# A change to a kernel

A Trainium2 kernel in Tile. Each change is traced through the code before it is run; then its result is given, and at the end why.

## The inputs

From the reference program:

~~~python
D_MODEL = 2048
BATCH = 1
SEQ = 256
DEPTH = 1
PLE_DIM = 256
R_HEADS = 16
R_HEAD = 64
R_WIDTH = R_HEADS * R_HEAD
DECAY_LORA = 64
AAA_LORA = 64
GATE_LORA = 160
R_GN_EPS = 64e-5
RWKV_COLS = 3 * R_WIDTH + DECAY_LORA + AAA_LORA + GATE_LORA
M_HEADS = 8
M_QK = 64
M_V = 128
M_WIDTH = M_HEADS * M_V
CONV_K = 4
CHUNK = 128
M_NORM_EPS = 1e-6
MLSTM_COLS = 2 * M_HEADS * M_QK + 2 * M_WIDTH + 2 * M_HEADS
GATE_COLS = 2 * D_MODEL
IN_COLS = RWKV_COLS + MLSTM_COLS + GATE_COLS
N_GROUPS = 4
EXPERTS_PER_GROUP = 8
N_EXPERTS = N_GROUPS * EXPERTS_PER_GROUP
TOP_K = 2
D_EXPERT = 512
MOE_BLOCK = 128
LN_EPS = 1e-5
ALPHA = (2 * DEPTH) ** 0.25
BETA = (8 * DEPTH) ** -0.25
kernel_name = 'hybrid_rwkv7_mlstm_hmoe_block'
F32 = jnp.float32
~~~

The reference program's inputs, by name, type and shape:

~~~text
x: float32 [1, 256, 2048]
p: float32 [1, 1, 256, 256]
w_in: float32 [1, 2048, 10544]
mu_shift: float32 [1, 3360]
w0: float32 [1, 1024]
w_w2: float32 [1, 64, 1024]
a0: float32 [1, 1024]
w_a2: float32 [1, 64, 1024]
w_g2: float32 [1, 160, 1024]
k_k: float32 [1, 1024]
k_a: float32 [1, 1024]
r_k: float32 [1, 16, 64]
lnx_w: float32 [1, 1024]
lnx_b: float32 [1, 1024]
conv_w: float32 [1, 4, 1024]
conv_b: float32 [1, 1024]
i_bias: float32 [1, 8]
f_bias: float32 [1, 8]
mh_w: float32 [1, 1024]
b_gate: float32 [1, 4096]
w_br: float32 [1, 1024, 2048]
w_bm: float32 [1, 1024, 2048]
w_out: float32 [1, 2048, 2048]
ln1_w: float32 [1, 2048]
ln1_b: float32 [1, 2048]
w_rg: float32 [1, 2048, 4]
b_rg: float32 [1, 4]
w_re: float32 [1, 2048, 32]
b_re: float32 [1, 32]
w_gate: float32 [1, 32, 2048, 512]
w_up: float32 [1, 32, 2048, 512]
w_down: float32 [1, 32, 512, 2048]
w_pg: float32 [1, 2048, 2048]
w_ple: float32 [1, 256, 2048]
ln2_w: float32 [1, 2048]
ln2_b: float32 [1, 2048]
~~~

## The kernel

This version passes the check below. Parts that the changes do not touch are left out, as marked.

~~~python
import math
from contextlib import ExitStack, nullcontext
import numpy as np
import concourse.bass as bass
import concourse.tile as tile
from concourse import mybir
from concourse._compat import with_exitstack
FT = mybir.dt.float32
FR = mybir.dt.float32r
I32 = mybir.dt.int32
AF = mybir.ActivationFunctionType
OP = mybir.AluOpType
AX = mybir.AxisListType
ENG = mybir.EngineType
D = 2048
T = 256
NE = 32
ALPHA = 2.0 ** 0.25
CDEC = math.exp(-0.5)
_VEC = {}
_n = 0
for _name, _w in (("mu_r", 8), ("mu_k", 8), ("mu_v", 8), ("mu_l", 3), ("w0", 8), ("a0", 8), ("k_k", 8),
                  ("k_a", 8), ("r_k", 8), ("lnx_w", 8), ("lnx_b", 8), ("cw0", 8), ("cw1", 8), ("cw2", 8),
                  ("cw3", 8), ("conv_b", 8), ("mh_w", 8), ("b_gate", 32)):
    _VEC[_name] = _n
    _n += _w
NVEC = _n
_CST = {}
_n = 0
for _name, _w in (("ident", 128), ("tris", 128), ("tri", 128), ("blk", 128), ("ones", 128),
                  ("io32", 32), ("eye32", 32), ("eye64", 64), ("nm1", 64), ("nm1t", 64), ("lv", 320),
                  ("row4", 2), ("tile", 1)):
    _CST[_name] = _n
    _n += _w
NCST = _n
def _constants():
    c = np.zeros((128, NCST), np.float32)
    p = np.arange(128)[:, None]
    j = np.arange(128)[None, :]
    def put(name, a):
        c[:, _CST[name]:_CST[name] + a.shape[1]] = a
    put("ident", p == j)
    put("tri", p <= j)
    put("tris", p < j)
    put("blk", (p // 64) == (j // 64))
    put("ones", np.ones((128, 128)))
    i = p % 64
    k = np.arange(64)[None, :]
    put("eye64", i == k)
    put("nm1", -1.0 * ((i % 2 == 1) & (k == i - 1)))
    put("nm1t", -1.0 * ((k % 2 == 1) & (i == k - 1)))
    put("lv", np.concatenate([((i // b) % 2 == 1) & (k // b == i // b - 1) for b in (2, 4, 8, 16, 32)], 1))
    put("eye32", p % 32 == np.arange(32)[None, :])
    put("io32", np.broadcast_to(np.arange(32) - 1.0e4, (128, 32)))
    put("row4", 4 * (p + 128 * np.arange(2)[None, :]) - 4096)
    put("tile", p // 32 + 4096)
    return c
def _selectors():
    s = np.zeros((8, 8, 128), np.float32)
    for h in range(8):
        s[h, h, :] = 1.0
    return s.reshape(8, 1024)
PG_AT = (-1, 8, 10, 12, 14, 16, 18, 20, 22, 24)
NPG = 206
AHEAD = 4
SKIP_TO = 24
PLE_K = (6, 8, 8, 8)
LN2_POOL = (0, 2, 4, 6)
LAST_N = 2
HOOK_GU, HOOK_LN, HOOK_IT = (-10, -5, 1, 7), 12, 17
Y_M1, Y_TG = (0, 1), (0, 1)
Y_PRO = (1, 1, 1, 2, 1, 1, 2, 2, 1, 1, 1, 1, 1, 2, 1, 2)
def _carve(t, off, *dims, p0=0, p1=128):
    n = int(np.prod(dims))
    ap = t[p0:p1, off:off + n]
    if len(dims) > 1:
        names = "abcde"[:len(dims)]
        ap = ap.rearrange("p (%s) -> p %s" % (" ".join(names), " ".join(names)),
                          **{m: d for m, d in zip(names, dims)})
    return ap
@with_exitstack
def hybrid_block(ctx: ExitStack, tc: tile.TileContext, xt, xp, vec, cst, sel8, rows, ln1c, pt, w_lora, w_rkv, w_qk,
                 w_mv, w_o, w_gt, lw, lg1, w_br, w_bm, w_out, ifb, w_rt, b_rt, w_gate, w_up, w_down, w_pg, out,
                 dbg=None):
    nc = tc.nc
    pe, act, dve, pool, sp = nc.tensor, nc.scalar, nc.vector, nc.gpsimd, nc.sync
    mm = pe.matmul
    sb = ctx.enter_context(tc.tile_pool(name="sb", bufs=1))
    ps = ctx.enter_context(tc.tile_pool(name="ps", bufs=1, space=bass.MemoryType.PSUM))
    ctx.enter_context(tc.manual_schedule())
    def dump(name, ap):
        if dbg is not None and name in dbg:
            sp.dma_start(dbg[name], ap)
    def bank2():
        return ps.tile([128, 2, 512], FT, name="dps", tag="d", bufs=2)
    def bank():
        return ps.tile([128, 512], FT, name="mps", tag="m", bufs=4)
    def big(i, dt=FT):
        return sb.tile([128, 4096], dt, name=f"B{i}", tag=f"B{i}")
    B = [big(i, FR if i in (2, 7, 8, 9) else FT) for i in range(12)]
    M = sb.tile([128, 1024], FT, name="M")
    C = sb.tile([128, NCST], FT, name="C")
    V = sb.tile([128, NVEC], FT, name="V")
    V1 = sb.tile([128, 35], FT, name="V1")
    sm = sb.tile([128, 160], FT, name="sm")
    def passing(dt=FT):
        return sb.tile([128, 1280], dt, name="R", tag="R")
    R0 = passing()
    def cst_(name, w=None, o=0):
        return C[:, _CST[name] + o:_CST[name] + o + (w or 128)]
    def v_(name, i):
        return V[:, _VEC[name] + i:_VEC[name] + i + 1]
    ident = cst_("ident")
    bdmask = cst_("tris", 256).bitcast(I32)
    xh = _carve(B[8], 0, 16, 256)
    xl = _carve(B[9], 0, 16, 256)
    wraw = [_carve(B[6], 1024 * i, 2, 512) for i in range(4)]
    wh = [_carve(B[7], 512 * i, 512) for i in range(4)]
    wl = [_carve(B[7], 2048 + 512 * i, 512) for i in range(4)]
    xraw = _carve(B[3], 0, 16, 256)
    eps_r = sm[:, 0:1]
    eps_m = sm[:, 1:2]
    eps_l = sm[:, 2:3]
    one_c = sm[:, 3:4]
    dve.memset(eps_r, 64e-5)
    dve.memset(eps_m, 1e-6)
    dve.memset(eps_l, 1e-5)
    dve.memset(one_c, 1.0)
    lwt = _carve(M, 0, 512)
    lg1t = _carve(M, 512, 256, p1=32)
    zl = _carve(M, 768, 256)
    zg0 = _carve(R0, 0, 256)
    zg1 = _carve(R0, 256, 256, p1=32)
    units = []
    loads, subs, between, at_step = [], [], {}, {}
    state = {"dma": 0, "split": 0, "sub": 0, "ps": None}
    def unit(kind, srcs, nk, ncol, mv, evac):
        u = len(units)
        units.append((kind, nk, ncol, mv, evac))
        for k in range(0, nk, 2):
            loads.append([s[:, k:k + 2, :] for s in srcs])
            subs.extend([(u, k, len(loads) - 1), (u, k + 1, len(loads) - 1)])
    def issue(n):
        while state["dma"] < min(n, len(loads)):
            i = state["dma"]
            o = 0
            for s in loads[i]:
                w = s.shape[-1]
                sp.dma_start(wraw[i % 4][:, :, o:o + w], s)
                o += w
            state["dma"] += 1
            if i in between:
                between[i]()
    def split(n):
        while state["split"] < min(n, len(subs)):
            i = state["split"]
            u, k, d = subs[i]
            ncol = units[u][2]
            src, h = wraw[d % 4][:, k % 2, :ncol], wh[i % 4][:, :ncol]
            act.activation(h, src, AF.Copy)
            dve.tensor_tensor(wl[i % 4][:, :ncol], src, h.bitcast(FT), op=OP.subtract)
            if k % 2 == 1:
                issue(d + 5)
            state["split"] += 1
    mixers, evacs = [], []
    clock = {"wait": 0}
    def empty(n=1, every=False):
        while n and evacs:
            try:
                next(evacs[0])
                n -= 1
            except StopIteration:
                evacs.pop(0)
        assert n or not evacs or not every
    def advance():
        empty()
        if not mixers:
            return
        if clock["wait"] > 0:
            clock["wait"] -= 1
            return
        while mixers:
            try:
                n = next(mixers[0])
            except StopIteration:
                mixers.pop(0)
                continue
            if n:
                clock["wait"] = n - 1
                return
    def drain():
        empty(100, True)
        while mixers:
            try:
                next(mixers[0])
            except StopIteration:
                mixers.pop(0)
    def run(hi):
        i = state["sub"]
# ... lines 200 to 245 left out
    Q = _carve(F1, 1548, 2, 256)
    Kp = _carve(F1, 2060, 2, 256)
    PR = _carve(K1, 0, 2, 2, 2, 128)
# ... lines 249 to 252 left out
    QK = _carve(K1, 3072, 2, 256)
# ... lines 254 to 257 left out
    BA = _carve(K2, 0, 2, 4, 4, 128)
    TG = _carve(K0, 0, 2, 4, 2, 64)
# ... lines 260 to 267 left out
    free = {"zr": -1, "zv": -1, "Q": -1, "o": -1, "y": -1}
    def shift_mix(dst, src, mu, omu):
        act.activation(dst, src, AF.Identity, bias=0.0, scale=omu)
        dve.scalar_tensor_tensor(dst[:, 1:], src[:, :255], mu, dst[:, 1:], op0=OP.mult, op1=OP.add)
    def chunk_of(p_, c):
        return p_[:, c // 2, (c % 2) * 256:(c % 2) * 256 + 256]
    def vm(name, i):
        return v_(name, i), V1[:, _VEC[name] + i:_VEC[name] + i + 1]
    def evac_lora(p_):
        mu, omu = vm("mu_l", 0)
        shift_mix(zl, chunk_of(p_, 0), mu, omu)
        mu, omu = vm("mu_l", 1)
        shift_mix(zg0, chunk_of(p_, 1), mu, omu)
        mu, omu = vm("mu_l", 2)
        shift_mix(zg1, chunk_of(p_, 2)[:32], mu[:32], omu[:32])
        act.activation(igfg, chunk_of(p_, 2), AF.Copy)
        yield
        act.activation(zl[:64], zl[:64], AF.Tanh)
        act.activation(zg0, zg0, AF.Sigmoid)
        act.activation(zg1, zg1, AF.Sigmoid)
    def evac_rk(g):
        def f(p_):
            while free["zr"] < g - 1:
                yield
            for c in range(2):
                shift_mix(zr[:, c], chunk_of(p_, c), *vm("mu_r", 2 * g + c))
                yield
                shift_mix(zk[:, c], chunk_of(p_, 2 + c), *vm("mu_k", 2 * g + c))
                yield
            if g:
                mixers.append(rwkv(g))
        return f
    def evac_v(g):
        def f(p_):
            while free["zv"] < g - 1:
                yield
            for c in range(4):
                shift_mix(zv[:, c // 2, c % 2], chunk_of(p_, c), *vm("mu_v", 2 * g + c))
                yield
            if g == 0:
                mixers.append(rwkv(0))
        return f
    def pairs(out_, lhsT, rhs):
        for i in range(2):
            r = slice(64 * i, 64 * i + 64)
            mm(out_[r], lhsT[r], rhs[r], start=True, stop=True)
    def rwkv(g):
# ... lines 315 to 318 left out
        yield Y_PRO[0]
        pw, pa, pg = bank(), bank(), bank()
        for c in range(2):
            o = slice(c * 256, c * 256 + 256)
            w = slice(c * 128, c * 128 + 128)
            w2 = slice(256 + c * 128, 384 + c * 128)
            mm(pw[:, o], lwt[:64, w], zl[:64], start=True, stop=True)
            mm(pa[:, o], lwt[64:, w], zl[64:], start=True, stop=True)
            mm(pg[:, o], lwt[:, w2], zg0, start=True, stop=False)
            mm(pg[:, o], lg1t[:, w], zg1, start=False, stop=True)
        for c in range(2):
            act.activation(cs[:, 2 * c:2 * c + 2, 1:], pw[:, c * 256:c * 256 + 256].rearrange(
                "p (t n) -> p t n", t=2), AF.Sigmoid, bias=v_("w0", 2 * g + c))
        yield Y_PRO[1]
# ... lines 333 to 355 left out
        for c in range(2):
            act.activation(kp[:, c], aa[:, c], AF.Identity, bias=V1[:, 27 + 2 * g + c:28 + 2 * g + c],
                           scale=v_("k_a", 2 * g + c))
        yield Y_PRO[7]
# ... lines 360 to 385 left out
        for tb in range(2):
# ... lines 387 to 400 left out
        for tb in range(2):
# ... lines 402 to 425 left out
        for q in range(2):
            dve.tensor_tensor(m1f[:, q::2, :], pA[q][:, :256].rearrange("p (a n) -> p a n", n=64),
                              cst_("nm1", 64)[:, None, :].to_broadcast([128, 4, 64]), op=OP.mult)
        dve.tensor_tensor(tgf[:, :, 0, :], m1f, bc8(cst_("eye64", 64)), op=OP.add)
        for i in range(2):
            r = slice(64 * i, 64 * i + 64)
            aef = BA[r, :, :, 2, r].rearrange("p s h n -> p (s h) n")
            dve.tensor_tensor(tgf[r, :, 1, :], aef, bc8(cst_("nm1t", 64)[r]), op=OP.mult)
        dve.tensor_tensor(tgf[:, :, 1, :], tgf[:, :, 1, :], bc8(cst_("eye64", 64)), op=OP.add)
        yield 2
        for lv in range(5):
# ... lines 437 to 456 left out
        for tb in range(2):
# ... lines 458 to 465 left out
        for tb in range(2):
# ... lines 467 to 522 left out
        py = bank()
# ... lines 524 to 538 left out
    def norm(ys, tb):
        n = len(ys)
        for q, y in enumerate(ys):
            m = mean[:, tb, q::n]
            dve.tensor_reduce(m, y, axis=AX.X, op=OP.add)
            dve.tensor_scalar(m, m, -1.0 / 64, None, op0=OP.mult)
            dve.tensor_tensor(yN[:, tb, q::n], y, m[:, :, None].to_broadcast([128, 4 // n, 64]), op=OP.add)
        act.activation(ysq[:, tb], yN[:, tb], AF.Square)
        dve.tensor_reduce(rstd[:, tb], ysq[:, tb], axis=AX.X, op=OP.add)
        act.activation(rstd[:, tb], rstd[:, tb], AF.Sqrt, scale=1.0 / 64, bias=eps_r)
        dve.reciprocal(rstd[:, tb], rstd[:, tb])
        dve.tensor_tensor(yN[:, tb], yN[:, tb], rstd[:, tb, :, None].to_broadcast([128, 4, 64]), op=OP.mult)
# ... lines 551 to 578 left out
        def f(p_):
            while free["zr"] < 3:
                yield
            for c in range(4):
                src, d, i = chunk_of(p_, c), dst[:, c], 4 * w + c
                act.activation(d, src, AF.Identity, scale=v_("cw3", i), bias=v_("conv_b", i))
                for j in range(1, 4):
                    dve.scalar_tensor_tensor(d[:, j:], src[:, :256 - j], v_("cw%d" % (3 - j), i), d[:, j:],
                                             op0=OP.mult, op1=OP.add)
                yield
            act.activation(sgq, dst, AF.Sigmoid)
            dve.scalar_tensor_tensor(dst, dst, 1.0 if w == 0 else 0.125, sgq, op0=OP.mult, op1=OP.mult)
        return f
    def evac_mv(w):
        def f(p_):
            while free["Q"] < 3:
                yield
            for tb in range(2):
                act.activation(vm_[:, tb, 4 * w:4 * w + 4, :128], p_[:, tb].rearrange("p (h n) -> p h n", h=4),
                               AF.Copy)
                yield
            if w == 0:
                pool.memset(vm_[:, :, :, 128:129], 1.0)
            else:
                mixers.append(mlstm())
        return f
    def evac_o(w):
        def f(p_):
            for b in range(2):
                act.activation(so[:, 4 * w + 2 * b:4 * w + 2 * b + 2].rearrange("p c t -> p (c t)"), p_[:, b],
                               AF.Sigmoid)
                yield
            free["o"] = w
        return f
# ... lines 613 to 619 left out
        for tb in range(2):
            pe.transpose(pc[:, tb * 128:tb * 128 + 128], igfg[:, tb * 128:tb * 128 + 128], ident)
        for tb in range(2):
# ... lines 623 to 644 left out
        for tb in range(2):
# ... lines 646 to 650 left out
        for tb in range(2):
# ... lines 652 to 657 left out
        held = {}
        def scores(h):
            c, n = h // 2, slice(64 * (h % 2), 64 * (h % 2) + 64)
            e = ew[h % 2]
            p0 = bank()
            held[h] = [p0]
            mm(p0[:, 256:], sel[:, h, :], Mrow, start=True, stop=True)
            mm(p0[:, :256], kT[n, c, :128], qT[n, c, :], start=True, stop=True)
            dve.tensor_scalar(e[:, :256], p0[:, 256:], gcol[:, 0, h:h + 1], 0.0, op0=OP.add, op1=OP.min)
            dve.tensor_scalar(e[:, 256:], p0[:, 384:], gcol[:, 1, h:h + 1], 0.0, op0=OP.add, op1=OP.min)
            act.activation(e, e, AF.Exp)
        def scores_late(h):
            c, n = h // 2, slice(64 * (h % 2), 64 * (h % 2) + 64)
            held[h].append(bank())
            mm(held[h][1][:, :128], kT[n, c, 128:], qT[n, c, 128:], start=True, stop=True)
        def finish(h):
            e = ew[h % 2]
            p0, p1 = held[h]
            ed = e.rearrange("p (a b) -> p a b", b=128)
            dve.tensor_tensor(ed[:, ::2, :], ed[:, ::2, :], cst_("tri")[:, None, :].to_broadcast([128, 2, 128]),
                              op=OP.mult)
            dve.tensor_tensor(e[:, :256], e[:, :256], p0[:, :256], op=OP.mult)
            dve.tensor_tensor(e[:, 256:], e[:, 256:], p1[:, :128], op=OP.mult)
        def values(h):
            e = ew[h % 2]
            pn = held[h][1][:, 128:386]
            mm(pn[:, :129], e[:, :128], vm_[:, 0, h, :], start=True, stop=True)
            mm(pn[:, 129:], e[:, 128:256], vm_[:, 0, h, :], start=True, stop=False)
            mm(pn[:, 129:], e[:, 256:], vm_[:, 1, h, :], start=False, stop=True)
            pn2 = pn.rearrange("p (s n) -> p s n", s=2)
            dve.scalar_tensor_tensor(den[:, :, None], pn2[:, :, 128:129], -1.0, mcol[:, :, h:h + 1], op0=OP.mult,
                                     op1=OP.max)
            dve.tensor_tensor(den[:, :, None], den[:, :, None], pn2[:, :, 128:129], op=OP.max)
            dve.reciprocal(den, den)
        def copy_out(h):
            pn2 = held.pop(h)[1][:, 128:386].rearrange("p (s n) -> p s n", s=2)
            for tb in range(2):
                act.activation(hN[:, tb, h, :], pn2[:, tb, :128], AF.Copy, scale=den[:, tb:tb + 1])
        def spread(h):
            for tb in range(2):
                dve.bn_stats(hst, hN[:, tb, h, :])
                dve.bn_aggr(hmv[:, tb, h], hst)
# ... lines 700 to 745 left out
    def evac_gate(u):
        def f(p_):
            for c in range(4):
                i = 4 * u + c
                act.activation(gates[i // 16][:, i % 16], chunk_of(p_, c), AF.Sigmoid, bias=v_("b_gate", i))
                yield
        return f
    fl = lambda a: a.rearrange("p c t -> p (c t)")
    ym, mix, xa = [], [], []
    def evac_br(u):
        def f(p_):
            for b in range(2):
                gt = fl(gates[0][:, 4 * u + 2 * b:4 * u + 2 * b + 2])
                dve.tensor_tensor(gt, gt, p_[:, b], op=OP.mult)
                yield
        return f
# ... lines 762 to 778 left out
    def evac_out(u):
        def f(p_):
            x1, xres = xa
            for tb in range(2):
                o = slice(512 * u, 512 * u + 512)
                dve.scalar_tensor_tensor(x1[:, tb, o], xres[:, tb, o], ALPHA, p_[:, tb], op0=OP.mult,
                                         op1=OP.add)
                dve.bn_stats(stats[:, tb, u], x1[:, tb, o])
                yield
        return f
    wg_ = [None] * 12
    def place(i):
        if wg_[i] is None:
            wg_[i] = big(i)
        return wg_[i]
    def expert(e):
        return 8 * (e % 4) + e // 4
    QS = (2, 1, 0, 3)
    gus = [(e, q) for e in range(NE) for q in QS]
    gu_free = [0, 1, 2, 3]
    gu_at, gu_place = {}, {}
    def load_gu(n=8, x=None):
        while n and gu_free and len(gu_at) < len(gus):
            n -= 1
            e, q = gus[len(gu_at)]
            gu_place[e, q] = gu_free.pop(0)
            w = gu_at[e, q] = place(gu_place[e, q])
            for j, src in enumerate((w_gate, w_up)):
                if x is None:
                    s = src[expert(e)].rearrange("(p k) f -> p (k f)", k=16)
                else:
                    s = src[bass.ds(x, 1)].rearrange("e (p k) f -> p (e k f)", k=16)
                sp.dma_start(w[:, j * 2048:j * 2048 + 2048], s[:, q * 2048:q * 2048 + 2048])
    ring = []
    for e in range(NE):
        ring += [("pg", PG_AT.index(e - 1), 0)] if e - 1 in PG_AT else []
        ring += [("dn", e, 0), ("dn", e, 1)]
    loaded, last_place = [0], []
    def item(*key):
        if key == ("dn", NE - 1, 1):
            return place(last_place[0])
        return place((10, 5, 6, 7)[ring.index(key) % 4])
    def load_items(n, used=lambda e: nullcontext()):
        for kind, e, q in ring[loaded[0]:loaded[0] + n]:
            w = item(kind, e, q)
            if kind == "dn":
              with used(e):
                  s = w_down[expert(e)].rearrange("(c p) n -> p c n", p=128)
                  w = w.rearrange("p (c n) -> p c n", c=2)
                  for c in range(2) if e == NE - 1 else (slice(0, 2),):
                      sp.dma_start(w[:, c], s[:, 2 * q:2 * q + 2][:, c])
            else:
                sp.dma_start(w[:, :18 * NPG], w_pg[e])
        loaded[0] += n
    lnr = _carve(B[11], 0, 2, 2048)
    lnc = _carve(sm, 128, 2, 16)
    def load_lnr():
        sp.dma_start(sm[:, 128:160], ln1c)
        for i in range(2):
            sp.dma_start(lnr[:, i], rows[i:i + 1, :].to_broadcast([128, 2048]))
    xm = (xh, xl)
    def u_rk(g):
        unit("T", [w_rkv[0, g], w_rkv[1, g]], 16, 512, xm, evac_rk(g))
    def u_v(g):
        unit("T", [w_rkv[2, g], w_rkv[2, g + 1]], 16, 512, xm, evac_v(g))
    def u_gt(*us):
        for u in us:
            unit("T", [w_gt[u]], 16, 512, xm, evac_gate(u))
# ... lines 847 to 887 left out
    def vec_ready():
        pool.memset(Gf.rearrange("p a b c -> p (a b c)"), 0.0)
        dve.tensor_scalar(V1[:, :27], V[:, :27], -1.0, 1.0, op0=OP.mult, op1=OP.add)
        dve.tensor_scalar(V1[:, 27:], V[:, _VEC["k_a"]:_VEC["k_a"] + 8], -1.0, 1.0, op0=OP.mult, op1=OP.add)
    def part_x(q):
        s = slice(4 * q, 4 * q + 4)
        act.activation(xh[:, s], xraw[:, s], AF.Copy)
        dve.tensor_tensor(xl[:, s], xraw[:, s], xh[:, s].bitcast(FT), op=OP.subtract)
# ... lines 896 to 902 left out
    drain()
    rw = passing()
    wrt = _carve(rw, 0, 16, 36)
    brt = _carve(rw, 576, 36)
# ... lines 907 to 914 left out
    for tb in range(2):
# ... lines 916 to 921 left out
    for tb in range(2):
# ... lines 923 to 933 left out
    def logits(k):
        j = k % 4
        for i in range(2):
            mm(plt[32 * j:32 * j + 32, 256 * i:256 * i + 256], wrt[:, k, 4 * i:4 * i + 32], x1T[:, k, :],
               start=k < 4 and i == 0, stop=k >= 12 and i == 1)
# ... lines 939 to 954 left out
        for tb in range(2):
# ... lines 956 to 966 left out
    for tb in range(2):
# ... lines 968 to 970 left out
    for tb in range(2):
        act.activation(acc[:, tb].rearrange("t (p k) -> t k p", k=16),
                       x1[:, tb].rearrange("t (k p) -> t k p", k=16), AF.Copy, scale=ALPHA)
    def ple(u, pp=None):
        n = min(NPG, D - NPG * u)
        o = slice(NPG * u, NPG * u + n)
        w, wp = (_carve(item("pg", u, 0), *a) for a in ((0, 16, NPG), (16 * NPG, 2, NPG)))
        halves = lambda b: b.rearrange("p (s n) -> p s n", s=2)[:, :, :n]
        pd = bank2() if u else None
        pp = halves(pd[:, 0] if u else pp)
        k0 = 0
        for k1 in PLE_K * (u == 0) + (16,):
            for k in range(k0, k1):
                for tb in range(2):
                    mm(pp[:, tb], x1T[:, k, tb * 128:tb * 128 + 128], w[:, k, :n], start=k == 0 and tb == 0,
                       stop=k == 15 and tb == 1)
            k0 = k1
            if k1 < 16:
                yield
        pq = halves(pd[:, 1] if u else bank())
        for tb in range(2):
            for k in range(2):
                mm(pq[:, tb], ptT[:, k, tb * 128:tb * 128 + 128], wp[:, k, :n], start=k == 0 and tb == 0,
                   stop=k == 1 and tb == 1)
        load_items(1, used)
        sg = _carve(passing(), 0, 2, NPG)[:, :, :n]
        act.activation(sg, pp, AF.Sigmoid)
        dve.tensor_tensor(sg, sg, pq, op=OP.mult)
        dve.tensor_tensor(acc[:, :, o], acc[:, :, o], sg, op=OP.add)
    pu, pu2 = bank2(), bank2()
    ple0 = ple(0, pu2[:, 1])
    next(ple0)
    dump("x1", x1)
    ro = [768]
    def rt(*dims):
        n = int(np.prod(dims))
        a = _carve(M, ro[0], *dims)
        ro[0] += n
        return a
# ... lines 1010 to 1012 left out
    def first_max(src, n, top, sel_):
        tmp = rt(2, n)
        t1 = rt(2, 1)
        dve.tensor_reduce(top, src, axis=AX.X, op=OP.max)
        dve.tensor_tensor(tmp, src, top.to_broadcast([128, 2, n]), op=OP.is_equal)
        dve.tensor_tensor(tmp, tmp, cst_("io32", n)[:, None, :].to_broadcast([128, 2, n]), op=OP.mult)
        dve.tensor_reduce(t1, tmp, axis=AX.X, op=OP.min)
        dve.tensor_tensor(sel_, tmp, t1.to_broadcast([128, 2, n]), op=OP.is_equal)
    gmx, gsel = rt(2, 1), rt(2, 4)
# ... lines 1022 to 1025 left out
    dve.tensor_tensor(lp, lgt[:, :, 4:].rearrange("p s (g e) -> p s g e", g=4), wide(gsel), op=OP.mult)
    dve.tensor_reduce(le, lp.rearrange("p s g e -> p s e g"), axis=AX.X, op=OP.add)
    m1, s1, m2, s2 = rt(2, 1), rt(2, 8), rt(2, 1), rt(2, 8)
    first_max(le, 8, m1, s1)
# ... lines 1030 to 1034 left out
    wts, rnk = (sb.tile([128, 2, 4, 8], FT, name=n) for n in ("wts", "rnk"))
# ... lines 1036 to 1042 left out
    mm(prk[:, 64:96], cst_("ones"), fe(msel, 1), start=False, stop=True)
    next(ple0)
    eg, gw = rt(2, 4), rt(2, 1)
    dve.tensor_tensor(eg, lgt[:, :, :4], gmx.to_broadcast([128, 2, 4]), op=OP.subtract)
# ... lines 1047 to 1052 left out
    cnt = sb.tile([1, 32], I32, name="cnt")
    dve.tensor_copy(cnt, prk[0:1, 64:96])
    nxt = V[0:1, 128:160].bitcast(I32)
    def plan():
        z, a, f, x = (V[0:1, 32 * i:32 * i + 32] for i in range(4))
# ... lines 1058 to 1071 left out
    def expert_weights():
        dve.tensor_reduce(gw, eg, axis=AX.X, op=OP.add)
        dve.reciprocal(gw, gw)
        dve.tensor_scalar(w1, ee, 1.0, None, op0=OP.add)
        dve.reciprocal(w1, w1)
        dve.tensor_tensor(w1, w1, gw, op=OP.mult)
        dve.tensor_tensor(w2, w1, ee, op=OP.mult)
        dve.tensor_tensor(s1, s1, w1.to_broadcast([128, 2, 8]), op=OP.mult)
        dve.tensor_tensor(s2, s2, w2.to_broadcast([128, 2, 8]), op=OP.mult)
        dve.tensor_tensor(wt12, s1, s2, op=OP.add)
        dve.tensor_tensor(wts, tall(wt12), wide(gsel), op=OP.mult)
    xg = _carve(B[11], 0, 16, 128)
    yq = _carve(B[11], 2048, 2048)
    OH = _carve(M, 0, 2, 128)
# ... lines 1086 to 1088 left out
    rsh = sm[:, 12:14]
    wsl, wsl2 = sm[:, 14:15], V1[:, 17:18]
    xgo = [_carve(C, _CST[n], 16, 32) for n in ("eye64", "tris")]
    hbo = [_carve(sm, 32, 128), _carve(V, 0, 128)]
    def gather(oh, dst, n):
        for k0 in range(0, 16, 4):
            pf = bank().rearrange("p (k s) -> p k s", k=4)[:, :, :n]
            for k in range(4):
                kc = k0 + k
                for tb in range(2):
                    mm(pf[:, k, :], x1[:, tb, kc * 128:kc * 128 + 128], oh[:, tb, :], start=tb == 0, stop=tb == 1)
            act.activation(dst[:, k0:k0 + 4, :], pf, AF.Copy)
    def hot_quad(e0):
        dve.tensor_tensor(OH.rearrange("p s (e n) -> p s e n", e=4),
                          rnk[:, :, :, e0 // 4, None].to_broadcast([128, 2, 4, 32]),
                          cst_("io32", 32)[:, None, None, :].to_broadcast([128, 2, 4, 32]), op=OP.is_equal)
    def gather_quad(e0, lo=0):
        gather(OH[:, :, lo:], xg[:, :, lo:], 128 - lo)
        dve.tensor_tensor(OH.rearrange("p s (e n) -> p s e n", e=4), OH.rearrange("p s (e n) -> p s e n", e=4),
                          wts[:, :, :, e0 // 4, None].to_broadcast([128, 2, 4, 32]), op=OP.mult)
    def up_part(e, q, xs, pu):
        w = _carve(gu_at[e, q], 0, 2, 4, 512)
        for k in range(4):
            for j in range(4):
                mm(pu[32 * j:32 * j + 32].rearrange("p (a f) -> p a f", a=2), xs[:, 4 * q + k, :],
                   w[:, :, k, 128 * j:128 * j + 128], start=q == QS[0] and k == 0,
                   stop=q == QS[-1] and k == 3)
    def glu(pu, dst):
        act.activation(dst, pu[:, :128], AF.Sigmoid)
        dve.tensor_tensor(dst, dst, pu[:, :128], op=OP.mult)
        dve.tensor_tensor(dst, dst, pu[:, 128:256], op=OP.mult)
    def turn_h(h):
        ph = bank()
        pe.transpose(ph[:, :128], h, ident)
        act.activation(h, ph[:, :128], AF.Copy)
        return h
    def down(e, hT_, pd=None, cs=range(4)):
        pd = bank() if pd is None else pd
        for c in cs:
            w = _carve(item("dn", e, c // 2), 0, 2, 2048)
            for j in range(4):
                mm(pd[32 * j:32 * j + 32, :], hT_[:, 32 * c:32 * c + 32], w[:, c % 2, 512 * j:512 * j + 512],
                   start=c == 0, stop=c == 3)
        return pd
    def weights(sw, swt):
        pw = bank()
        for tb in range(2):
            pe.transpose(pw[:, tb * 128:tb * 128 + 128], sw[:, tb, :], ident)
        act.activation(swt, pw[:, :256], AF.Copy)
        return pw
    def scatter():
        SWT = _carve(passing(), 0, 256)
        weights(OH, SWT)
        yield
        for j in range(4):
            pt_, o = bank2(), slice(512 * j, 512 * j + 512)
            for tb in range(2):
                mm(pt_[:, tb, :], SWT[:, tb * 128:tb * 128 + 128], yq[:, o], start=True, stop=True)
            dve.tensor_tensor(acc[:, :, o], acc[:, :, o], pt_, op=OP.add)
    def hot(dst, e, base, n):
        dve.tensor_scalar(rsh, rnk[:, :, e % 4, e // 4], float(-base), None, op0=OP.add)
        for tb in range(2):
            dve.tensor_scalar(dst[:, tb, :].rearrange("p (j n) -> p j n", j=n),
                              cst_("io32", 32)[:, None, :].to_broadcast([128, n, 32]), rsh[:, tb:tb + 1], None,
                              op0=OP.is_equal)
    def pick(oh, src=None, yo=None):
        src = x1 if src is None else src
        yo = _carve(passing(), 0, 512) if yo is None else yo
        pz = bank()
        for tb in range(2):
            for j in range(4):
                mm(pz[32 * j:32 * j + 32, :], oh[:, tb, :], src[:, tb, 512 * j:512 * j + 512], start=tb == 0,
                   stop=tb == 1)
        act.activation(yo, pz, AF.Copy)
        return yo
    def turn(yo, dst):
        pz = bank()
        for i in range(4):
            pe.transpose(pz[:, 128 * i:128 * i + 128], yo[:, 128 * i:128 * i + 128], ident)
        act.activation(dst.rearrange("p (j i) s -> p i j s", i=4),
                       pz.rearrange("p (i j s) -> p i j s", i=4, s=32), AF.Copy)
    def gather_over(e, base, dst):
        hot(OHo, e, base, 1)
        turn(pick(OHo), dst)
    def hot_over(e, base, r, at=512):
        oh = _carve(r, at, 2, 128)
        hot(oh, e, base, 4)
        return oh.bitcast(FT)
    def turn_over(e, oh, ws, pw=None):
        pw = bank() if pw is None else pw
        for tb in range(2):
            pe.transpose(pw[:, tb * 128:tb * 128 + 128], oh[:, tb], ident)
        for tb in range(2):
            mm(pw[:, 256:257], oh[:, tb], wts[:, tb, e % 4, e // 4:e // 4 + 1], start=tb == 0, stop=tb == 1)
        dve.tensor_copy(ws, pw[:, 256:257])
        return pw
    def put_over(pw, r):
        act.activation(_carve(r, 1024, 256), pw[:, :256], AF.Copy)
    def weights_over(e, base, r):
        put_over(turn_over(e, hot_over(e, base, r), wsl), r)
    def scatter_over(pd, r, zs, ws=wsl):
        yh, yl, oht = _carve(r, 0, 512), _carve(r, 512, 512), _carve(r, 1024, 256)
        act.activation(yh, pd, AF.Copy, scale=ws)
        dve.scalar_tensor_tensor(yl, pd, ws, yh.bitcast(FT), op0=OP.mult, op1=OP.subtract)
        for tb in range(2):
            pz = [bank() if z is None else z for z in zs[4 * tb:4 * tb + 4]]
            for y in (yh, yl):
                for j, z in enumerate(pz):
                    q = slice(32 * j, 32 * j + 32)
                    mm(z, oht[q, tb * 128:tb * 128 + 128], y[q], start=y is yh, stop=y is yl)
            for j, z in enumerate(pz):
                o = slice(512 * j, 512 * j + 512)
                dve.tensor_tensor(acc[:, tb, o], acc[:, tb, o], z, op=OP.add)
    def block_over(e, base, h):
        r = passing(FR)
        pd = down(e, turn_h(h))
        weights_over(e, base, r)
        scatter_over(pd, r, [None] * 8)
    def rest(e, c0, base):
        if base < T:
            with tc.If(c0 > base):
                gather_over(e, base, xgo[0])
                pu = bank()
                for q in QS:
                    up_part(e, q, xgo[0], pu[:, :256])
                glu(pu, hbo[0])
                block_over(e, base, hbo[0])
                rest(e, c0, base + 32)
    def count(e, **kw):
        return nc.values_load(cnt[0:1, expert(e):expert(e) + 1], min_val=0, max_val=256,
                              skip_runtime_bounds_check_because="a count of 256 tokens", **kw)
    def used(e):
        return tc.If(count(e, engines=(ENG.SP,)) > 0)
    lr = _carve(yq, 0, 512)
    lj = _carve(yq, 512, 2, 512)
    same = _carve(yq, 1536, 128)
    oh_l = _carve(yq, 1664, 2, 128)
    ar = _carve(M, 256, 512)
    wrow, idx = V1[:, 3:4], V1[:, 4:5].bitcast(I32)
    mvj, dj, sj, mrow, rrow, stj = V1[:, 5:7], V1[:, 7:8], V1[:, 8:9], V1[:, 9:10], V1[:, 10:11], V1[:, 11:17]
    def last_ready():
        pool.memset(lr, 0.0)
        for j in range(4):
            sp.dma_start(lr[32 * j:32 * j + 2], rows[2:4, 512 * j:512 * j + 512])
        dve.tensor_copy(same.rearrange("p (j n) -> p j n", j=4),
                        cst_("eye32", 32)[:, None, :].to_broadcast([128, 4, 32]))
    def spread_rows(ln2):
        r = passing(FR)
        rh, rl, sel = _carve(r, 0, 512), _carve(r, 512, 512), _carve(r, 1024, 2, 128)
        act.activation(rh, lr, AF.Copy)
        dve.tensor_tensor(rl, lr, rh.bitcast(FT), op=OP.subtract)
        dve.tensor_copy(sel, cst_("eye32", 2)[:, :, None].to_broadcast([128, 2, 128]))
        yield
        for j in range(4):
            n = slice(32 * j, 32 * j + 2)
            for i in range(2):
                pz = bank()
                mm(pz, sel[n, i, :], rh[n], start=True, stop=False)
                mm(pz, sel[n, i, :], rl[n], start=False, stop=True)
                act.activation(ln2[:, i, 512 * j:512 * j + 512], pz, AF.Copy)
                dve.tensor_copy(lj[32 * j:32 * j + 32, i], pz[32 * j:32 * j + 32])
            yield
    def norm_all(ln2, ob):
        for tb in range(2):
            for u in range(4):
                dve.bn_stats(stats[:, tb, u], acc[:, tb, 512 * u:512 * u + 512])
            dve.bn_aggr(mv[:, tb], stats[:, tb])
            act.activation(mv[:, tb, 1:2], mv[:, tb, 1:2], AF.Sqrt, bias=eps_l)
        for tb in range(2):
            dve.reciprocal(mv[:, tb, 1:2], mv[:, tb, 1:2])
        yield
        for tb in range(2):
            for u in range(4):
                o = slice(512 * u, 512 * u + 512)
                a, z = acc[:, tb, o], ob[:, tb, o]
                dve.scalar_tensor_tensor(z, a, mv[:, tb, 0:1], ln2[:, 0, o], op0=OP.subtract, op1=OP.mult)
                if 4 * tb + u in LN2_POOL:
                    act.activation(z, z, AF.Copy, scale=mv[:, tb, 1:2])
                    pool.tensor_tensor(z, z, ln2[:, 1, o], op=OP.add)
                else:
                    dve.scalar_tensor_tensor(z, z, mv[:, tb, 1:2], ln2[:, 1, o], op0=OP.mult, op1=OP.add)
                if u == 3:
                    sp.dma_start(out[tb * 128:tb * 128 + 128, :], ob[:, tb])
                yield
    def rows_ready(base):
        hot(oh_l, NE - 1, base, 4)
        pick(oh_l[:, :, :32], acc, ar)
        pw = bank()
        for tb in range(2):
            mm(pw[:, :1], oh_l[:, tb, :], wts[:, tb, (NE - 1) % 4, (NE - 1) // 4, None], start=tb == 0, stop=tb == 1)
        for tb in range(2):
            mm(pw[:, 1:2], oh_l[:, tb, :], cst_("row4", 1, tb), start=tb == 0, stop=tb == 1)
        dve.tensor_copy(wrow, pw[:, :1])
        dve.tensor_tensor(idx, pw[:, 1:2], cst_("tile", 1), op=OP.add)
    def rows_out(pd):
        z = _carve(passing(), 0, 512)
        dve.scalar_tensor_tensor(z, pd, wrow, ar, op0=OP.mult, op1=OP.add)
        dve.bn_stats(stj, z)
        dve.bn_aggr(mvj, stj)
        pz = bank()
        mm(pz[:, :1], same, mvj[:, :1], start=True, stop=True)
        dve.scalar_tensor_tensor(dj, pz[:, :1], -0.25, mvj[:, :1], op0=OP.mult, op1=OP.add)
        dve.scalar_tensor_tensor(sj, dj, dj, mvj[:, 1:2], op0=OP.mult, op1=OP.add)
        mm(pz[:, 1:2], same, sj, start=True, stop=True)
        dve.tensor_scalar(mrow, pz[:, :1], 0.25, None, op0=OP.mult)
        act.activation(rrow, pz[:, 1:2], AF.Sqrt, scale=0.25, bias=eps_l)
        dve.scalar_tensor_tensor(z, z, mrow, lj[:, 0], op0=OP.subtract, op1=OP.mult)
        dve.reciprocal(rrow, rrow)
        dve.scalar_tensor_tensor(z, z, rrow, lj[:, 1], op0=OP.mult, op1=OP.add)
        pool.indirect_dma_start(out=out.rearrange("t (j n) -> (t j) n", j=4),
                                out_offset=bass.IndirectOffsetOnAxis(ap=idx, axis=0), in_=z, in_offset=None,
                                bounds_check=4 * T - 1, oob_is_err=False)
    hot_quad(0)
    yo = pick(OH[:, :, :32])
    c0 = count(0)
    next(ple0)
    turn(yo, xg[:, :, :32])
    next(ple0)
    expert_weights()
    plan()
    with tc.If(c0 > 32):
        gather_over(0, 32, xgo[0])
        with tc.If(c0 > 64):
            gather_over(0, 64, xgo[1])
    for e in range(NE - 1):
        i = e % 4
        with tc.If(c0 > 96):
            rest(e, c0, 96)
            gather_over(e, 32, xgo[0])
            gather_over(e, 64, xgo[1])
        sr = iter(())
        if e < NE - 2:
            hot(OHo, e + 1, 32, 1)
            hot(OHn, e + 1, 64, 1)
        else:
            ln2 = _carve(place((10, 5, 6, 7)[(len(ring) - 1) % 4]), 0, 2, 2048)
            sr = spread_rows(ln2)
        if e:
            pu, pu2 = bank2(), bank2()
        pus = [pu[:, 0, :256], pu[:, 1, :256], pu2[:, 0, :256]]
        some = lambda: tc.If(c0 > 0) if e else nullcontext()
        for q in QS:
            with some():
                up_part(e, q, xg[:, :, 32 * i:32 * i + 32], pus[0])
                if q == QS[-1]:
                    glu(pus[0], hb)
            with tc.If(c0 > 32):
                up_part(e, q, xgo[0], pus[1])
                with tc.If(c0 > 64):
                    up_part(e, q, xgo[1], pus[2])
            gu_free.append(gu_place[e, q])
            if e == 0:
                load_gu()
            next(sr, None)
        list(sr)
        if e == 0:
            list(ple0)
            gather_quad(0, 32)
        with tc.If(c0 > 32):
            glu(pus[1], hbo[0])
            with tc.If(c0 > 64):
                glu(pus[2], hbo[1])
        if e:
            v = nc.values_load(nxt[0:1, e:e + 1], min_val=0, max_val=NE, engines=(ENG.SP,),
                               skip_runtime_bounds_check_because="an expert, or 0")
            with tc.If(v > 0):
                load_gu(4, nc.s_assert_within(v - 1, 0, NE - 1, skip_runtime_bounds_check_because="v is positive"))
        if e == NE - 2:
            last_place.append(gu_free.pop())
            load_items(2, used)
        c1 = count(e + 1)
        if e < NE - 2:
            ry = passing()
            with tc.If(c1 > 32):
                yo = pick(OHo, None, _carve(ry, 0, 512))
                with tc.If(c1 > 64):
                    yo2 = pick(OHn, None, _carve(ry, 512, 512))
                    turn(yo2, xgo[1])
                turn(yo, xgo[0])
        pd = down(e, turn_h(hb))
        zs = [None, pu2[:, 0], None, None, None, None, pu2[:, 1], pu2[:, 0]]
        if e == NE - 2:
            pul, zs[1] = pu2[:, 0, :256], None
            up_part(e + 1, QS[0], xg[:, :, 96:], pul)
        if e >= NE - 4:
            r = passing(FR)
            weights_over(e, 0, r)
            if e == NE - 2:
                up_part(e + 1, QS[1], xg[:, :, 96:], pul)
            scatter_over(pd, r, [None] * 8)
        if e == NE - 2:
            up_part(e + 1, QS[2], xg[:, :, 96:], pul)
        for j in range(4 if e < NE - 4 else 0):
            src, dst = pd[32 * j:32 * j + 32, :], yq[32 * i:32 * i + 32, 512 * j:512 * j + 512]
            act.activation(dst, src, AF.Copy)
        r = passing(FR)
        oh = hot_over(e, 32, r)
        oh2 = hot_over(e, 64, r, 0)
        with tc.If(c0 > 32):
            turn_h(hbo[0])
            put_over(turn_over(e, oh, wsl), r)
            with tc.If(c0 > 64):
                turn_over(e, oh2, wsl2, pu[:, 1])
                down(e, turn_h(hbo[1]), pu[:, 0])
            down(e, hbo[0], pu2[:, 1])
        if e < NE - 3:
            load_items(2, used)
        with tc.If(c0 > 32):
            scatter_over(pu2[:, 1], r, zs)
            with tc.If(c0 > 64):
                put_over(pu[:, 1], r)
                scatter_over(pu[:, 0], r, [None] * 8, wsl2)
        c0 = c1
        if i == 3:
            sc = scatter()
            next(sc)
            hot_quad(e + 1)
            gather_quad(e + 1)
            list(sc)
        if e == NE - 4:
            last_ready()
            rows_ready(0)
        if e in PG_AT:
            list(ple(PG_AT.index(e)))
            if e == PG_AT[-1]:
                gu_free.append(4)
    e = NE - 1
    ob = _carve(item("dn", NE - 2, 0), 0, 2, 2048)
    na = norm_all(ln2, ob)
    next(na)
    pd = bank()
    up_part(e, QS[3], xg[:, :, 96:], pul)
    for _ in range(LAST_N):
        next(na)
    glu(pul, hb)
    hT = turn_h(hb)
    act.activation(sm[:, 15:16], one_c, AF.Sqrt)
    list(na)
    down(e, hT, pd)
    rows_out(pd)
    def rest_last(base):
        if base < T:
            with tc.If(c0 > base):
                gather_over(e, base, xgo[0])
                pu = bank()
                for q in QS:
                    up_part(e, q, xgo[0], pu[:, :256])
                glu(pu, hbo[0])
                rows_ready(base)
                rows_out(down(e, turn_h(hbo[0])))
                rest_last(base + 32)
    rest_last(32)
def _layout(i):
    f = lambda n: np.asarray(i[n])[0]
    A = np.ascontiguousarray
    perm = (16 * np.arange(128)[None, :] + np.arange(16)[:, None]).reshape(-1)
    kp = lambda w, n: A(w.reshape(n, 128, w.shape[1]).transpose(1, 0, 2))
    tiles = lambda w, c: A(np.stack([kp(w[:, o:o + c], w.shape[0] // 128) for o in range(0, w.shape[1], c)]))
    x, p, w_in = np.asarray(i["x"])[0], f("p"), f("w_in")
    a = {}
    a["xt"] = kp(x.T, 16)
    a["xp"] = A(x[:, perm])
    cols = {"mu_l": np.zeros(384, np.float32)}
    mu = f("mu_shift")
    cols["mu_r"], cols["mu_k"], cols["mu_v"] = mu[:1024], mu[1024:2048], mu[2048:3072]
    cols["mu_l"][:288] = mu[3072:]
    for n in ("w0", "a0", "k_k", "k_a", "lnx_w", "lnx_b", "conv_b", "mh_w", "b_gate"):
        cols[n] = f(n)
    cols["r_k"] = f("r_k").reshape(-1)
    for j in range(4):
        cols["cw%d" % j] = f("conv_w")[j]
    vec = np.zeros((128, NVEC), np.float32)
    for n, v in cols.items():
        vec[:, _VEC[n]:_VEC[n] + v.size // 128] = v.reshape(-1, 128).T
    a["vec"] = vec
    a["cst"] = _constants()
    a["sel8"] = _selectors()
    a["ln1c"] = A(np.concatenate([f("ln1_w").reshape(128, 16), f("ln1_b").reshape(128, 16)], 1))
    a["rows"] = A(np.stack([f("ln1_w")[perm], f("ln1_b")[perm], f("ln2_w"), f("ln2_b")]))
    a["pt"] = kp(p.T, 2)
    lora = np.zeros((D, 384), np.float32)
    lora[:, :288] = w_in[:, 3072:3360]
    lora[:, 288:296] = w_in[:, 5408:5416]
    lora[:, 320:328] = w_in[:, 5416:5424]
    a["w_lora"] = kp(lora, 16)
    a["w_rkv"] = A(tiles(w_in[:, :3072], 256).reshape(3, 4, 128, 16, 256))
    a["w_qk"] = tiles(w_in[:, 3360:4384], 512)
    a["w_mv"] = tiles(w_in[:, 4384:5408], 512)
    a["w_o"] = tiles(w_in[:, 5424:6448], 512)
    a["w_gt"] = tiles(w_in[:, 6448:], 512)
    low = np.concatenate([np.concatenate([f("w_w2"), f("w_a2")], 0).reshape(128, 4, 256),
                          f("w_g2")[:128].reshape(128, 4, 256)], 2)
    a["lw"] = A(low.transpose(1, 0, 2))
    a["lg1"] = A(f("w_g2")[128:].reshape(32, 4, 256).transpose(1, 0, 2))
    a["w_br"] = tiles(f("w_br"), 512)
    a["w_bm"] = tiles(f("w_bm"), 512)
    a["w_out"] = tiles(f("w_out")[:, perm], 512)
    a["ifb"] = A(np.concatenate([f("i_bias"), f("f_bias")])[None])
    a["w_rt"] = A(np.concatenate([f("w_rg"), f("w_re")], 1).reshape(128, 16, 36))
    a["b_rt"] = A(np.concatenate([f("b_rg"), f("b_re")])[None])
    for n in ("w_gate", "w_up", "w_down"):
        a[n] = A(f(n))
    n = -(-D // NPG)
    wpg, wpl = np.zeros((128, 16, n * NPG), np.float32), np.zeros((128, 2, n * NPG), np.float32)
    wpg[:, :, :D], wpl[:, :, :D] = f("w_pg").reshape(128, 16, D), kp(f("w_ple"), 2)
    cut = lambda w, m: w.reshape(128, m, n, NPG).transpose(2, 0, 1, 3).reshape(n, 128, m * NPG)
    a["w_pg"] = A(np.concatenate([cut(wpg, 16), cut(wpl, 2)], 2))
    return a
_INS = ["xt", "xp", "vec", "cst", "sel8", "rows", "ln1c", "pt", "w_lora", "w_rkv", "w_qk", "w_mv", "w_o", "w_gt", "lw",
        "lg1", "w_br", "w_bm", "w_out", "ifb", "w_rt", "b_rt", "w_gate", "w_up", "w_down", "w_pg"]
_OUTS = [((256, 2048), "float32")]
def kernel(**inputs):
    import numpy as _np
    import concourse.bacc as _bacc
    import concourse.tile as _tile
    from concourse import mybir as _mybir
    from concourse.bass_utils import run_bass_kernel_spmd as _run
    nc = _bacc.Bacc("TRN2", target_bir_lowering=False, num_devices=1)
    laid = _layout(inputs)
    arrays, args = {}, []
    for name in _INS:
        a = laid[name]
        arrays[f"in_{name}_dram"] = a
        args.append(nc.dram_tensor(f"in_{name}_dram", a.shape, _mybir.dt.from_np(a.dtype), kind="ExternalInput").ap())
    for i, (shape, dtype) in enumerate(_OUTS):
        dt = _mybir.dt.from_np(_np.dtype(dtype))
        args.append(nc.dram_tensor(f"out_{i}_dram", shape, dt, kind="ExternalOutput").ap())
    with _tile.TileContext(nc) as tc:
        hybrid_block(tc, *args)
    r = _run(nc, [arrays], core_ids=[0])
    got = tuple(r.results[0][f"out_{i}_dram"] for i in range(len(_OUTS)))
    return got[0].reshape(1, 256, 2048)
~~~

## The check

Each version is built for the chip and then run in the instruction-level simulator with its race detector on. The run must end, and the outputs must be finite and agree with the reference within bounds. A version can fail by a data race, a semaphore race, a deadlock, NaN or inf, wrong values, a read of memory that it has not written, or a refusal by the build. The simulator fills memory that was never written with NaN and refuses most reads of bytes that still belong to an earlier tile. Tile gives a tile its slot at its first write; tiles of one tag take their slots in the order in which the code first writes them, while other ready work may be reordered; a deadlock over slots is found when the kernel is built.

## Change 1, to the kernel above

~~~diff
--- before.py
+++ after.py
@@ -66,7 +66,7 @@
 SKIP_TO = 24
 PLE_K = (6, 8, 8, 8)
 LN2_POOL = (0, 2, 4, 6)
-LAST_N = 2
+LAST_N = (2, 2, 2)
 HOOK_GU, HOOK_LN, HOOK_IT = (-10, -5, 1, 7), 12, 17
 Y_M1, Y_TG = (0, 1), (0, 1)
 Y_PRO = (1, 1, 1, 2, 1, 1, 2, 2, 1, 1, 1, 1, 1, 2, 1, 2)
@@ -1224,7 +1224,7 @@
     same = _carve(yq, 1536, 128)
     oh_l = _carve(yq, 1664, 2, 128)
     ar = _carve(M, 256, 512)
-    wrow, idx = V1[:, 3:4], V1[:, 4:5].bitcast(I32)
+    at_rows = {NE - 2: (V1[:, 18:19], V1[:, 19:20].bitcast(I32)), NE - 1: (V1[:, 3:4], V1[:, 4:5].bitcast(I32))}
     mvj, dj, sj, mrow, rrow, stj = V1[:, 5:7], V1[:, 7:8], V1[:, 8:9], V1[:, 9:10], V1[:, 10:11], V1[:, 11:17]
     def last_ready():
         pool.memset(lr, 0.0)
@@ -1270,34 +1270,41 @@
                 if u == 3:
                     sp.dma_start(out[tb * 128:tb * 128 + 128, :], ob[:, tb])
                 yield
-    def rows_ready(base):
-        hot(oh_l, NE - 1, base, 4)
+    def rows_ready(e, base):
+        w, idx = at_rows[e]
+        hot(oh_l, e, base, 4)
         pick(oh_l[:, :, :32], acc, ar)
         pw = bank()
         for tb in range(2):
-            mm(pw[:, :1], oh_l[:, tb, :], wts[:, tb, (NE - 1) % 4, (NE - 1) // 4, None], start=tb == 0, stop=tb == 1)
+            mm(pw[:, :1], oh_l[:, tb, :], wts[:, tb, e % 4, e // 4, None], start=tb == 0, stop=tb == 1)
         for tb in range(2):
             mm(pw[:, 1:2], oh_l[:, tb, :], cst_("row4", 1, tb), start=tb == 0, stop=tb == 1)
-        dve.tensor_copy(wrow, pw[:, :1])
+        dve.tensor_copy(w, pw[:, :1])
         dve.tensor_tensor(idx, pw[:, 1:2], cst_("tile", 1), op=OP.add)
-    def rows_out(pd):
-        z = _carve(passing(), 0, 512)
-        dve.scalar_tensor_tensor(z, pd, wrow, ar, op0=OP.mult, op1=OP.add)
+    def rows_norm(e, pd, z):
+        dve.scalar_tensor_tensor(z, pd, at_rows[e][0], ar, op0=OP.mult, op1=OP.add)
         dve.bn_stats(stj, z)
         dve.bn_aggr(mvj, stj)
+        yield
         pz = bank()
         mm(pz[:, :1], same, mvj[:, :1], start=True, stop=True)
         dve.scalar_tensor_tensor(dj, pz[:, :1], -0.25, mvj[:, :1], op0=OP.mult, op1=OP.add)
         dve.scalar_tensor_tensor(sj, dj, dj, mvj[:, 1:2], op0=OP.mult, op1=OP.add)
+        yield
         mm(pz[:, 1:2], same, sj, start=True, stop=True)
         dve.tensor_scalar(mrow, pz[:, :1], 0.25, None, op0=OP.mult)
         act.activation(rrow, pz[:, 1:2], AF.Sqrt, scale=0.25, bias=eps_l)
         dve.scalar_tensor_tensor(z, z, mrow, lj[:, 0], op0=OP.subtract, op1=OP.mult)
         dve.reciprocal(rrow, rrow)
         dve.scalar_tensor_tensor(z, z, rrow, lj[:, 1], op0=OP.mult, op1=OP.add)
+    def rows_put(e, z):
         pool.indirect_dma_start(out=out.rearrange("t (j n) -> (t j) n", j=4),
-                                out_offset=bass.IndirectOffsetOnAxis(ap=idx, axis=0), in_=z, in_offset=None,
+                                out_offset=bass.IndirectOffsetOnAxis(ap=at_rows[e][1], axis=0), in_=z, in_offset=None,
                                 bounds_check=4 * T - 1, oob_is_err=False)
+    def rows_out(e, pd):
+        z = _carve(passing(), 0, 512)
+        list(rows_norm(e, pd, z))
+        rows_put(e, z)
     hot_quad(0)
     yo = pick(OH[:, :, :32])
     c0 = count(0)
@@ -1368,16 +1375,17 @@
         pd = down(e, turn_h(hb))
         zs = [None, pu2[:, 0], None, None, None, None, pu2[:, 1], pu2[:, 0]]
         if e == NE - 2:
-            pul, zs[1] = pu2[:, 0, :256], None
+            pul, zs = pu2[:, 0, :256], [None] * 8
+            z0 = _carve(C, _CST["eye64"], 512)
+            rn = rows_norm(e, pd, z0)
+            next(rn)
+            next(rn)
             up_part(e + 1, QS[0], xg[:, :, 96:], pul)
-        if e >= NE - 4:
+            list(rn)
+        elif e >= NE - 4:
             r = passing(FR)
             weights_over(e, 0, r)
-            if e == NE - 2:
-                up_part(e + 1, QS[1], xg[:, :, 96:], pul)
             scatter_over(pd, r, [None] * 8)
-        if e == NE - 2:
-            up_part(e + 1, QS[2], xg[:, :, 96:], pul)
         for j in range(4 if e < NE - 4 else 0):
             src, dst = pd[32 * j:32 * j + 32, :], yq[32 * i:32 * i + 32, 512 * j:512 * j + 512]
             act.activation(dst, src, AF.Copy)
@@ -1407,25 +1415,26 @@
             list(sc)
         if e == NE - 4:
             last_ready()
-            rows_ready(0)
+            rows_ready(NE - 2, 0)
         if e in PG_AT:
             list(ple(PG_AT.index(e)))
             if e == PG_AT[-1]:
                 gu_free.append(4)
     e = NE - 1
+    rows_ready(e, 0)
     ob = _carve(item("dn", NE - 2, 0), 0, 2, 2048)
     na = norm_all(ln2, ob)
     next(na)
-    pd = bank()
-    up_part(e, QS[3], xg[:, :, 96:], pul)
-    for _ in range(LAST_N):
-        next(na)
+    for q in range(1, 4):
+        up_part(e, QS[q], xg[:, :, 96:], pul)
+        for _ in range(LAST_N[q - 1]):
+            next(na)
     glu(pul, hb)
     hT = turn_h(hb)
     act.activation(sm[:, 15:16], one_c, AF.Sqrt)
     list(na)
-    down(e, hT, pd)
-    rows_out(pd)
+    rows_put(NE - 2, z0)
+    rows_out(e, down(e, hT))
     def rest_last(base):
         if base < T:
             with tc.If(c0 > base):
@@ -1434,8 +1443,8 @@
                 for q in QS:
                     up_part(e, q, xgo[0], pu[:, :256])
                 glu(pu, hbo[0])
-                rows_ready(base)
-                rows_out(down(e, turn_h(hbo[0])))
+                rows_ready(e, base)
+                rows_out(e, down(e, turn_h(hbo[0])))
                 rest_last(base + 32)
     rest_last(32)
 def _layout(i):
~~~

### Trace

1. The hunks, in the diff's order.
 - `LAST_N` becomes a triple, one count for each remaining `up_part`.
 - `at_rows` gives expert 30 the columns V1[18], V1[19]; expert 31 keeps V1[3], V1[4].
 - `rows_ready` takes `e`; it touches `oh_l` (yq 1664..1920), `ar` (M 256..768) and two PSUM "m" tiles.
 - `rows_out` splits into the generator `rows_norm` (two yields), `rows_put`, and a wrapper.
 - At e=30, `scatter_over` of the base block becomes `rows_norm` into `z0` (C from `eye64`, 512 columns). `zs` becomes eight None, and only `up_part` QS[0] stays in the loop.
 - At e=28, `rows_ready(NE - 2, 0)` replaces the call for 31.
 - After the loop: `rows_ready(31, 0)`, three `up_part` calls between norm steps, then `rows_put(30, z0)` and `rows_out(31, ...)`.
 - `rest_last` passes `e`.

2. Is `ar` complete for expert 30 when it is picked at the end of e=28? `expert(e)` is 8*(e%4)+e//4, so program index 30 is expert 23 in group 2, and 31 is in group 3. Each token selects one group through `gsel`, so a token of group 2 receives only indices with e%4==2: 2, 6, ..., 26, 30. Index 26 goes to `acc` by `scatter()` at e=27, and overflow blocks add in their own iteration. `PG_AT` ends at 24, so the ple sums are in. Index 28 is group 0 and 29 is group 1. Only expert 30's own term is missing, and `rows_norm` adds it.

3. Is `ar` complete for expert 31 after the loop? Index 27 scatters at e=27, and index 30's overflow concerns group 2. It is complete.

4. Can two paths write the same output row? Rows of 30 and 31 belong to different groups. Unused slots have an all-zero one-hot column, so the index is `p//32 + 4096`, above `bounds_check=4 * T - 1` = 1023, and is dropped. Used slots give 4t-4096+j+4096 = 4t+j. The norm's own `sp.dma_start(out...)` writes all rows with values that lack expert 30's base block and expert 31, and `rows_put` stands after `list(na)`, so code order makes the correct rows land last. Tile derives waits for these writes to `out`; the earlier `rows_out` relied on the same pair.

5. Expert 30's tokens of rank 32 and above: they still go to `acc` by `scatter_over(pu2[:, 1], r, zs)` or `rest(e, c0, 96)`, and `norm_all` comes later. They are not in the base block, whose ranks are 0..31. `wsl`, formerly written by `weights_over`, is written in the overflow branch by `turn_over(e, oh, wsl)` before its read. No reader loses its writer.

6. Does `z0` clobber a live constant? Widths from `eye64`: 64+64+64+320 = 512, ending exactly at `row4`. `row4` and `tile`, read by `rows_ready(31, 0)`, are intact, and `eye32` and `io32` lie below. These are exactly the bytes of `xgo[0]`. Its readers at e=30 are `up_part(e, q, xgo[0], pus[1])`, in code before `z0` is written. The look-ahead turn into `xgo[0]` is under `if e < NE - 2`, so it does not run at 30. The next writer is `gather_over` in `rest_last`, after `rows_put(NE - 2, z0)`. Both orders are write-after-read pairs on the tile C, which Tile tracks.

7. Are V1[18] and V1[19] free? V1 is 35 wide; `stj` ends at 17 and `wsl2` is 17:18. The generators that read `omu` and the `k_a` complement ended before `drain()` finished. The left-out definitions (OHo, OHn, hb, stats) are not visible; OHo and OHn need 64 columns each and hb 128, too wide for V1. No printed line touches 18 or 19.

8. The generator at e=30. The first `next(rn)` reads `pd` and `ar` and writes `z0`, `stj`, `mvj`. The second takes `pz`, multiplies with `same`, and forms `dj` and `sj`. `up_part` QS[0] follows and takes no "m" tile. `list(rn)` then finishes: `mrow`, `rrow`, `z0`. `same` comes from `last_ready` at e=28, called before `rows_ready`. `lj` comes from `spread_rows`, exhausted by `list(sr)` earlier in e=30. V1[5:17] is next written by expert 31's `rows_norm`, after `z0` is finished.

9. PSUM for `pul`. QS[0] opens the group in pu2[:, 0] at e=30, and QS[1..3] continue after the loop. Does a matmul with start land in that bank meanwhile? The old `zs[7]` was pu2[:, 0], whose start would clear the has_written bits there, as the Trainium skill states for a zero region on the PSUM page. Now `zs = [None] * 8`. The overflow branch uses pu[:, 0], pu[:, 1] and pu2[:, 1], which are other banks. `pus[2]` shares the bank, but its `glu` is earlier, and QS[0], k=0 starts anew on each of the four quadrants. No `bank2()` follows e=30 (`ple` ends at 24), so no later "d" tile waits for the slot of pu2.

10. "m" slots (4): at e=30 these are the `turn_h` tile, `pd`, `pz`, then eight in the overflow in groups of four, each fully used before the next. `scatter_over` reads pu2[:, 1], a "d" tile. After the loop, ahead of `rest_last(32)`: `pick`, `pw`, `turn_h`, `down`, `pz`. No tile is held while four others are needed, so no slot cycle forms. Tag R holds one tile: the r of e=30 has its last use before `passing()` in `rows_out`, and `z0` avoids R.

11. Weights for the later `up_part` calls: `gu_free` at e=30 is five places. Four go to expert 31 and the fifth, through `gu_free.pop()`, to dn 31,1. Ring length is 64+10 = 74, so `ob` (index 70) is B6, `ln2` is B5, dn 31,0 is B10. None overlaps the gu places 0..4. `xg[:, :, 96:]` is untouched after e=27.

12. Norm steps: one first yield, then eight. The three `next` pairs take six, and `list(na)` takes two. No `next` meets StopIteration. `hb` is overwritten by `glu(pul, hb)` after expert 30's `turn_h` was consumed by `down`.

13. An unused expert 30: `hb` stays finite from before, its weight is 0 and `ar` is 0, so z is 0, the variance is 0 plus eps, and all indices are dropped. No NaN arises from this.

14. Operand legality: `z0` takes one PSUM tensor input (`pd`) and one SBUF input (`ar`), all starting at partition 0; `dj` likewise takes one PSUM input. The indirect DMA reads a [128, 512] SBUF slice as before.

15. Weighing: no fault was found. The riskiest new access is `z0` over `xgo[0]` across the end of the loop; it is closed by `rows_put(NE - 2, z0)` standing before `rest_last(32)`, with the look-ahead barred by `if e < NE - 2`. The remaining doubt lies in unseen users of V1[18:20]. The forecast is that the version passes.

Verdict before the run: it passes the check (chance of passing: 87 in 100).

### Result

The version passed the check.

## Why change 1 passed

A near version deadlocked:

~~~text
DeadlockException: Deadlock detected!
Tile mps_48762 (needed by I-48759, BassTileConditionalBlock from kernel.py::1403) is waiting for a slot of tag 'm' of pool 'ps' (bufs=4); only 1 of that tag's slots is held (by mps_48696), but this control-flow block can't start until as many are free as its body uses.
If the tiles on a line above must be live at the same time, raise bufs= for their tag or give some of them another tag.
  line 1525, in kernel: with _tile.TileContext(nc) as tc:
~~~

From that version to this one:

~~~diff
--- before.py
+++ after.py
@@ -1380,6 +1380,7 @@
             rn = rows_norm(e, pd, z0)
             next(rn)
+            next(rn)
             up_part(e + 1, QS[0], xg[:, :, 96:], pul)
-            next(rn)
+            list(rn)
         elif e >= NE - 4:
             r = passing(FR)
@@ -1420,5 +1421,4 @@
             if e == PG_AT[-1]:
                 gu_free.append(4)
-    list(rn)
     e = NE - 1
     rows_ready(e, 0)
~~~

The place most likely to break is the "m" tag, which has four slots (`bufs=4`). In `rows_norm`, `pz = bank()` is first written by `mm(pz[:, :1], same, mvj[:, :1], ...)` after the first yield. It is last read by `act.activation(rrow, pz[:, 1:2], ...)` after the second, so it is held while the generator is suspended there.

At e=30, `zs = [None] * 8` makes `scatter_over(pu2[:, 1], r, zs)` take four "m" banks per group, inside `with tc.If(c0 > 32):`. The message states the rule: a control-flow block cannot start until as many slots are free as its body uses. With `pz` held, three of four are free.

In the near version the generator's second `next(rn)` came after `up_part`, and `list(rn)` stood after the loop. `pz` therefore stayed live across that block, while its last use came behind the block in the code. The message fits: one slot is held, by mps_48696, and in the printed code only `pz` is an "m" tile written before that block and read after it. The waiting block, line 1403 when counted from the diff's hunk header, is the `with tc.If(c0 > 32):` around the scatter.

In this version `list(rn)` directly follows `up_part(e + 1, QS[0], xg[:, :, 96:], pul)`. It releases `pz` before the overflow blocks that follow, and all four slots can come free.

On a chip. No chip run of this version is shown, and a pass in the simulator leaves that open.

The trace in hindsight. The forecast was right. Step 8 ("`list(rn)` then finishes") with step 10 ("No tile is held while four others are needed") decided it, though step 10 quoted no closing line and the last step named `z0` as riskiest instead.

Step 10's "eight in the overflow" is false: with both nested branches the overflow of e=30 takes 19 "m" tiles, two `turn_h`, one `turn_over` and 8 + 8 in `scatter_over`, the latter in groups of four. Its list for e=30 also leaves out the eight banks of `spread_rows` and those under `with tc.If(c0 > 96):`. Step 6's "Its readers at e=30 are" one `up_part` is incomplete: `rest` also reads `xgo[0]`, earlier in the iteration. Step 5's two paths to `acc` are incomplete as well: ranks 64 to 95 go by `scatter_over(pu[:, 0], r, [None] * 8, wsl2)`. Step 7's "No printed line touches 18 or 19" holds only after `drain()`: `vec_ready` writes `V1[:, :27]`, and `evac_v` reads those columns through `vm("mu_v", ...)`.

The pass settles, in the simulator, the doubt about V1[18:20], which rested on left-out definitions.

To carry over. When a generator that holds a PSUM tile is stepped around `tc.If` blocks, check that the tile's last use stands before any block whose body needs every slot of that tag for other tiles.
